# A change to a kernel

A Trainium2 kernel in raw Bass. Each change is traced through the code before it is run; then its result is given, and at the end why.

## The inputs

From the reference program:

~~~python
D_MODEL = 2048
BATCH = 1
SEQ = 512
DEPTH = 1
CHUNK = 64
W_A = D_MODEL // 2
W_B = D_MODEL // 2
D_MIX = W_A + W_B
H_A = 8
D_K = W_A // H_A
D_V = W_A // H_A
CONV_WIDTH = 31
N_IN = 4 * W_A + 3 * W_B
EPS = 1e-6
LB_FLOOR = 1e-30
kernel_name = "hgrn2_conformer_hybrid_trunk"
_drawn_inputs = setup_inputs
def setup_inputs(seed: int = 0) -> dict:
    key = jax.random.key(seed)
    ks = jax.random.split(key, 12)
    f32 = jnp.float32
    x = jax.random.normal(ks[0], (BATCH, SEQ, D_MODEL), f32)
    pre_norm_g = 1.0 + 0.05 * jax.random.normal(ks[1], (DEPTH, D_MODEL), f32)
    post_norm_g = 1.0 + 0.05 * jax.random.normal(ks[2], (DEPTH, D_MODEL), f32)
    w_in = jax.random.normal(ks[3], (DEPTH, D_MODEL, N_IN), f32) * D_MODEL ** -0.5
    lb_logits = 0.5 * jax.random.normal(ks[4], (DEPTH, W_A), f32)
    hg_norm_g = 1.0 + 0.05 * jax.random.normal(ks[5], (DEPTH, D_V), f32)
    dw_kernel = jax.random.normal(ks[6], (DEPTH, CONV_WIDTH, W_B), f32) * CONV_WIDTH ** -0.5
    dw_bias = 0.02 * jax.random.normal(ks[7], (DEPTH, W_B), f32)
    conv_ln_g = 1.0 + 0.05 * jax.random.normal(ks[8], (DEPTH, W_B), f32)
    conv_ln_b = 0.02 * jax.random.normal(ks[9], (DEPTH, W_B), f32)
    w_out = jax.random.normal(ks[10], (DEPTH, D_MIX, D_MODEL), f32) * D_MIX ** -0.5
    return {"x": x, "pre_norm_g": pre_norm_g, "post_norm_g": post_norm_g, "w_in": w_in,
            "lb_logits": lb_logits, "hg_norm_g": hg_norm_g, "dw_kernel": dw_kernel,
            "dw_bias": dw_bias, "conv_ln_g": conv_ln_g, "conv_ln_b": conv_ln_b, "w_out": w_out}
def setup_inputs(seed=0):
    import zlib
    import numpy as np
    out = dict(_drawn_inputs(seed))
    spreads = {}
    factors = {'dw_bias': 3.836, 'conv_ln_g': 2.777, 'conv_ln_b': 7.651}
    for name, (base, spread) in spreads.items():
        noise = np.random.default_rng([zlib.crc32(name.encode()), seed]).standard_normal(out[name].shape)
        drawn = base * np.exp(spread * noise) if base else spread * noise
        out[name] = __import__('jax').numpy.asarray(drawn.astype(out[name].dtype))
    for name, factor in factors.items():
        out[name] = (out[name] * factor).astype(out[name].dtype)
    return out
~~~

## The kernel

This version passes the check below. Parts that the changes do not touch are left out, as marked.

~~~python
from contextlib import ExitStack
import concourse.bass as bass
from concourse import mybir
def build_layer(nc, x, pre_norm_g, post_norm_g, w_in, lb_logits, hg_norm_g, dw_kernel, dw_bias,
                conv_ln_g, conv_ln_b, w_out, out):
    fp32, fp32r, i8 = mybir.dt.float32, mybir.dt.float32r, mybir.dt.int8
    ALU, ACT, AX = mybir.AluOpType, mybir.ActivationFunctionType, mybir.AxisListType
    ds = bass.ds
    P = 128
    _, T, D = x.shape
    W_A = lb_logits.shape[1]
    W_B = dw_bias.shape[1]
    TAPS = dw_kernel.shape[1]
    H = W_A // P
    J = W_B // P
    KT = D // P
    HK = KT // 2
    TT = T // P
    UW = HK * P
    RING = 4
    EPS, LB_FLOOR = 1e-6, 1e-30
    Q_SCALE = float(P) ** -0.5
    LN2_50 = 34.657359027997264
    WARM = 20
# ... lines 25 to 31 stand in the diff
        vals_now = [("V",) + step for step in V_STEPS[4 * (j - 1):4 * j]]
        UNITS += conv + vals_now if j == J - 1 else [unit for both in zip(conv, vals_now) for unit in both]
    N_HEAD = len(UNITS)
    UNIT_AT = {unit: n for n, unit in enumerate(UNITS)}
# ... lines 36 to 40 left out
    CHUNKS = D // 512
    OUT_U = (W_A + W_B) // (2 * P)
    N_FAST = N_OUT + OUT_U
    HU = OUT_U // 2
    STEPS = [("P1", u) for u in range(HU)] + [("C", 0)] + [("P2", u) for u in range(HU)] + [("P5", u) for u in range(HU)]
    for at, kind in enumerate(("P6", "P7", "P3", "P4")):
# ... lines 47 to 55 left out
        kind, u = step
        low, high = u, HU + u
# ... lines 58 to 61 left out
    SIDE = {step: i for i, step in enumerate([step for step in STEPS if step[0] in ("P5", "P6", "P7", "P3")])}
    SIDES = 3
# ... lines 64 to 72 left out
    def v_load_of(kind, u):
# ... lines 74 to 95 stand in the diff
        for s, k in enumerate(counts):
            TAPS_AT.setdefault(first + s, []).append((j, w, w + k))
# ... lines 98 to 104 left out
    RUN, GROUP = 8, 32
    GROUPS = P // GROUP
    MID_W = [GROUP - RUN * (i + 1) for i in range(3)]
# ... lines 108 to 118 left out
    with ctx:
        def sb(name, shape, dt=fp32):
            return ctx.enter_context(nc.sbuf_tensor(name, shape, dt))
        def sems(names):
            return [ctx.enter_context(nc.semaphore(n)) for n in names.split()]
        h_hi = sb("h_hi", [P, KT * T], fp32r)
        h_lo = sb("h_lo", [P, KT * T], fp32r)
        w_raw = sb("w_raw", [P, RING * UW])
        w_hi = sb("w_hi", [P, RING * UW], fp32r)
        w_lo = sb("w_lo", [P, RING * UW], fp32r)
        mix = sb("mix", [P, KT * T])
        gates = sb("gates", [P, J * T])
        work = sb("work", [P, 20 * T + HALF])
        def part(n, k=1):
# ... lines 133 to 140 left out
        sq_hi = w_hi[:, sq_slot * UW:sq_slot * UW + T]
        sq_lo = w_hi[:, sq_slot * UW + T:sq_slot * UW + 2 * T]
# ... lines 143 to 150 stand in the diff
        pair_c21 = part(16, 2)
        sides = sb("sides", [P, 2 * SIDES * T], fp32r)
        side_hi = [sides[:, 2 * r * T:(2 * r + 1) * T] for r in range(SIDES)]
        side_lo = [sides[:, (2 * r + 1) * T:(2 * r + 2) * T] for r in range(SIDES)]
# ... lines 155 to 168 left out
        par3 = par[:, 0:NPAR * J].rearrange("p (n j) -> p n j", j=J)
        HGC = NPAR * J
        tap = sb("tap", [P, 2 * (TAPS + 1)])
# ... lines 172 to 176 left out
        ssq = sb("ssq", [P, TT * CHUNKS])
        rst = sb("rst", [P, 2 * TT])
# ... lines 179 to 182 left out
        def bank(n, k=1):
            return banks[:, n * 512:(n + k) * 512]
# ... lines 185 to 191 stand in the diff
        raw_in = sems("raw_in0 raw_in1 raw_in2 raw_in3")
        (hi_done, lo_done, unit_done) = sems("hi_done lo_done unit_done")
        (pool_c, ident_ready, masks_ready, par_t, par_ready, lb_v, lb_s) = sems(
            "pool_c ident_ready masks_ready par_t par_ready lb_v lb_s")
        (gain_t, gain_col, eps_ready, x_ss, x_rst, x_scaled, x_tr, x_hi, x_lo, x_sq, x_ln) = sems(
# ... lines 197 to 202 stand in the diff
        (gate_taken, gate_s, gate_ls, gate_sig, gate_ready) = sems(
# ... lines 204 to 211 stand in the diff
            "lev_d lev_e lev_ready kdec_e kdec_ready qdec_e qdec_ready ebl_ready")
        (lev_done, vals_ready, kt_done, kt_taken, probs_done) = sems(
            "lev_done vals_ready kt_done kt_taken probs_done")
        (st_done, st_v, o_done, osq_done, osq_hi, norm_done, rs_s, on_done, head_done) = sems(
            "st_done st_v o_done osq_done osq_hi norm_done rs_s on_done head_done")
        (mhi_done, mlo_done, y_mm, y_taken, y_sq, y_ssum, y_rs, y_out) = sems(
            "mhi_done mlo_done y_mm y_taken y_sq y_ssum y_rs y_out")
# ... lines 219 to 229 left out
        def after(t, i, blocks=TT):
# ... lines 231 to 236 left out
        EARLY, LATE = slice(0, T // 2), slice(T // 2, T)
# ... lines 238 to 248 left out
        def out_parts(tt):
            w = 512 if tt == TT - 1 else D
            return [(a, a + w) for a in range(0, D, w)]
        def run_pairs(m):
# ... lines 253 to 264 stand in the diff
        def by_head(t):
            return t.rearrange("p (a k) -> p a k", k=P)
# ... lines 267 to 274 left out
        def _(sp):
            def load_unit(n, slot, src, width):
                sp.dma_start(w_raw[:, slot * UW:(slot + 1) * UW].rearrange("p (k c) -> p k c", c=width),
                             src.rearrange("(k p) c -> p k c", p=P)).then_inc(raw_in[slot], 16)
            def in_unit(n, slot, half, col):
# ... lines 280 to 288 stand in the diff
            def conv_load(n):
                if n in V_RAW:
# ... lines 291 to 297 left out
                    else:
                        name, j, half = UNITS[n]
# ... lines 300 to 306 stand in the diff
                if tt < 2:
                    for half in range(2):
                        a, b = half * UW, (half + 1) * UW
                        sp.dma_start(mix[:, tt * D + a:tt * D + b], x[0, tt * P:(tt + 1) * P, a:b]).then_inc(x_in[2 * tt + half], 16)
                else:
                    sp.dma_start(mix[:, tt * D:(tt + 1) * D], x[0, tt * P:(tt + 1) * P, :]).then_inc(x_in[2 + tt], 16)
# ... lines 313 to 365 left out
        def _(pool):
# ... lines 367 to 401 left out
            def v_lo_unit(n, u):
# ... lines 403 to 434 stand in the diff
                else:
                    pool.wait_ge(v_added[u], V_LANDED[kind] - 16)
                if kind == "P6":
# ... lines 438 to 443 stand in the diff
                            accum_op=ALU.add).then_inc(v_added[u], 16)
# ... lines 445 to 447 left out
            for n in range(RING, N_HEAD):
# ... lines 449 to 455 left out
                if n == 12:
# ... lines 457 to 464 stand in the diff
            for n in (N_FAST, N_FAST + 1):
# ... lines 466 to 489 left out
        def _(act):
            A = nc.scalar.activation
            def hi_unit(n, slot, q, first=False, squares=None, raw=None):
                raw = slot if raw is None else raw
                act.wait_ge(raw_in[raw], 16 * (q + 1))
                if squares is not None:
                    act.wait_ge(norm_done, squares)
                if not first:
                    act.wait_ge(unit_done, n - RING + 1)
                a = slice(slot * UW, (slot + 1) * UW)
                A(w_hi[:, a], w_raw[:, raw * UW:(raw + 1) * UW], ACT.Copy).then_inc(hi_done, 1)
# ... lines 501 to 508 left out
            def x_root(tt, sums):
                act.wait_ge(x_ss, sums)
                A(rst[:, tt:tt + 1], ssq[:, tt:tt + 1], ACT.Ln, scale=1.0 / D, bias=EPSB).then_inc(x_ln, 1)
                act.wait_ge(x_ln, tt + 1)
                A(rst[:, tt:tt + 1], rst[:, tt:tt + 1], ACT.Exp, scale=-0.5).then_inc(x_rst, 1)
            def x_stats_halves(tt):
                for half in range(2):
                    act.wait_ge(x_in[2 * tt + half], 16)
                    A(gates[:, half * UW:(half + 1) * UW], mix[:, tt * D + half * UW:tt * D + (half + 1) * UW], ACT.Square,
                      accum_out=ssq[:, 4 + 2 * tt + half:5 + 2 * tt + half]).then_inc(x_sq, 1)
                act.wait_ge(x_sq, 2 * tt + 2)
                A(ssq[:, tt:tt + 1], ssq[:, 4 + 2 * tt:5 + 2 * tt], ACT.Identity,
                  bias=ssq[:, 5 + 2 * tt:6 + 2 * tt]).then_inc(x_ss, 1)
                x_root(tt, tt + 1)
# ... lines 523 to 531 stand in the diff
                x_hi_part(0, k)
            hi_unit(2, 2, 0, first=True)
            for k in range(4, 12):
                x_hi_part(0, k)
# ... lines 536 to 546 stand in the diff
            A(lbw[:, 0:H], lbw[:, 0:H], ACT.Exp).then_inc(lb_s, 1)
# ... lines 548 to 550 left out
            def v_hi_unit(n, kind, u):
# ... lines 552 to 555 left out
                else:
                    r = V_RAW[n]
                    act.wait_ge(v_third, u + 1) if kind == "P7" else act.wait_ge(raw_in[r % RING], 16 * (r // RING + 1))
                    src = v_raw(kind, u)
# ... lines 560 to 571 stand in the diff
                unit = UNITS[n] if n < N_HEAD else None
# ... lines 573 to 589 left out
                if s >= 2 and UNITS[s - 2][0] == "UG" and UNITS[s - 2][2] == 1:
                    act.wait_ge(ug_taken, UNITS[s - 2][1] + 1)
                    A(glu, glu, ACT.Exp).then_inc(glu_ready, 1)
# ... lines 593 to 600 stand in the diff
                    act.wait_ge(vacc_done, j - 1)
                A((t1, t2)[j % 2], mix[:, (H + j) * T:(H + j + 1) * T], ACT.Square).then_inc(csq_done, 1)
# ... lines 603 to 669 left out
            def late(g, u, first, last=False):
                if u == 0:
# ... lines 672 to 674 left out
                    A(sgate, bank(1), ACT.Copy).then_inc(gate_taken, 1)
# ... lines 676 to 682 stand in the diff
                    act.wait_ge(gate_ls, g + 1)
                    A(t4, t4, ACT.Exp).then_inc(gate_sig, 1)
# ... lines 685 to 722 left out
            def mix_hi(at):
                m = MIX_AT[at]
                act.wait_ge(unit_done, N_OUT - 1 if at < HK else N_OUT)
                if m < H:
                    act.wait_ge(head_done, m + 1)
                else:
                    act.wait_ge(ln_v, 7 * (m - H + 1))
                A(h_hi[:, at * T:(at + 1) * T], mix[:, m * T:(m + 1) * T], ACT.Copy).then_inc(mhi_done, 1)
            squares = [0]
            def square(c, tt, y):
                if squares[0]:
                    act.wait_ge(y_sq, squares[0])
# ... lines 735 to 824 left out
        def _(dve):
            V = nc.vector
            V.memset(epsb[:], EPS).then_inc(eps_ready, 1)
# ... lines 828 to 837 stand in the diff
                                       ALU.mult, ALU.subtract).then_inc(x_lo, 1)
            dve.wait_ge(ident_ready, 1)
            V.tensor_copy(ones_r[:, :], ones[:, :])
# ... lines 841 to 855 stand in the diff
            V.tensor_copy(par[:, :], bank(2)[:, 0:NPAR * J + 1]).then_inc(par_ready, 1)
# ... lines 857 to 871 left out
            def conv_taps(j, r, a, b):
                acc = bank(2 + r)
                tp = tap[:, r * (TAPS + 1):(r + 1) * (TAPS + 1)]
# ... lines 875 to 889 stand in the diff
                    V.tensor_tensor(lnr, lnr, y, ALU.add).then_inc(ysum_done, 1)
            def finish_conv(j, r, s):
# ... lines 892 to 921 stand in the diff
                if before[0] == "U" and before[2] == 1:
                    j, r = before[1], before[1] % 2
# ... lines 924 to 951 stand in the diff
                    y = mix[:, (H + j) * T:(H + j + 1) * T]
# ... lines 953 to 1135 left out
            for u in range(HEAD_U):
# ... lines 1137 to 1143 stand in the diff
                if u >= 6:
# ... lines 1145 to 1154 left out
                head_rest(h, False)
            def mix_lo(at):
                m = MIX_AT[at]
                dve.wait_ge(mhi_done, at + 1)
                a = slice(at * T, (at + 1) * T)
                V.tensor_tensor(h_lo[:, a], mix[:, m * T:(m + 1) * T], h_hi[:, a].bitcast(fp32), ALU.subtract).then_inc(mlo_done, 1)
            def take_y(c, tt, y, src):
                V.tensor_tensor(y, src, gates[:, c * 512:(c + 1) * 512], ALU.mult).then_inc(y_taken, 1)
            def sum_sides(n, at):
                i, k = SUM_PARTS[at]
# ... lines 1165 to 1273 left out
        def _(pe):
# ... lines 1275 to 1280 left out
            pe.wait_ge(gain_in, 16)
# ... lines 1282 to 1288 stand in the diff
                    if mark and k % 4 == 3:
                        ins.then_inc(x_tr, 1)
            def half_products(n, th, part, k0, k1):
                b, half = n // 2, n % 2
                v = slice(th * T // 2, (th + 1) * T // 2)
# ... lines 1294 to 1300 stand in the diff
                        if part == 1:
                            pe.wait_ge(x_lo, KT * th + kt + 1)
                    ins = mm(bank(b)[:, v], w, h, start=part == 0 and kt == 0, stop=part == 2 and kt == KT - 1)
                return ins
            pe.wait_ge(gain_col, 1)
# ... lines 1306 to 1330 stand in the diff
                    pe.wait_ge(x_lo, KT + 4)
# ... lines 1332 to 1342 left out
            def project(n, slot, half, b):
                pe.wait_ge(lo_done, n + 1)
                for k in range(HK):
# ... lines 1346 to 1373 stand in the diff
                            ah, al = side_hi[r][:, a], side_lo[r][:, a]
                        w = slice(slot * UW + k * 512, slot * UW + (k + 1) * 512)
                        first, last = u == 0 and k == 0, u == HU - 1 and k == 1
                        mm(bank(b + n), ah, w_hi[:, w], start=first, stop=False)
                        mm(bank(b + n), ah, w_lo[:, w], start=False, stop=False)
                        ins = mm(bank(b + n), al, w_hi[:, w], start=False, stop=last)
                ins.then_inc(unit_done, 1)
# ... lines 1381 to 1472 left out
            with pe.Fori(2, H) as h:
                head(h, False, False)
            def out_products(slot_n, s, tt, first, last):
                for k in range(2):
                    a = slice((2 * s + k) * T + tt * P, (2 * s + k) * T + (tt + 1) * P)
                    w = slice(slot_n * UW + k * 512, slot_n * UW + (k + 1) * 512)
                    o = bank(tt)
                    mm(o, h_hi[:, a], w_hi[:, w], start=first and k == 0, stop=False)
                    mm(o, h_hi[:, a], w_lo[:, w], start=False, stop=False)
                    ins = mm(o, h_lo[:, a], w_hi[:, w], start=False, stop=last and k == 1)
                return ins
            for s in range(OUT_U):
                n = N_OUT + s
                slot(H - 1, s, False, last=True)
# ... lines 1487 to 1497 left out
            for m, (kind, u) in enumerate(STEPS[:-len(LAST_C)]):
# ... lines 1499 to 1508 left out
                if u == 0 and kind in ("P5", "P7"):
# ... lines 1510 to 1516 stand in the diff
                    pe.wait_ge(fast_lo, m - 1)
# ... lines 1518 to 1521 left out
def kernel(**inputs):
# ... lines 1523 to 1527 left out
    for name in _INS:
        a = np.ascontiguousarray(inputs[name])
        arrays[f"in_{name}"] = a
        args.append(nc.dram_tensor(f"in_{name}", a.shape, mybir.dt.from_np(a.dtype), kind="ExternalInput").ap())
# ... lines 1532 to 1536 left out
~~~

## The check

Each version is built for the chip and then run in the instruction-level simulator with its race detector on. The run must end, and the outputs must be finite and agree with the reference within bounds. A version can fail by a data race, a semaphore race, a deadlock, NaN or inf, wrong values, a read of memory that it has not written, or a refusal by the build. The simulator fills memory that was never written with NaN and refuses most reads of bytes that still belong to an earlier tile.

## Change 1, to the kernel above

~~~diff
--- before.py
+++ after.py
@@ -25,7 +25,7 @@
     FIRST = (0, 2, 1, 3)
     AHEAD = 2
     HEAD_U = 8
-    V_STEPS = [(kind, u) for kind in ("P1", "P2", "P5", "P6", "P7", "P3", "P4") for u in range(KT // 4)]
+    V_STEPS = [(kind, u) for kind in ("P1", "P2", "P5", "P7", "P6", "P3", "P4") for u in range(KT // 4)]
     UNITS = [("UG", 0, 0), ("UG", 0, 1), ("U", 0, 0), ("U", 0, 1)]
     for j in range(1, J):
         conv = [(name, j, half) for name in ("UG", "U") for half in range(2)]
@@ -74,22 +74,21 @@
         return {"P1": (u, COL_V), "P2": (KT // 4 + u, COL_V), "P7": (u, COL_V), "P3": (KT // 4 + u, COL_V2)}[kind]
     def v_added_to(kind, u):
         return {"P5": (u, COL_V), "P6": (KT // 4 + u, COL_V2), "P4": (KT // 4 + u, COL_V)}[kind]
+    V_X, OUT_X = ("P1", "P5", "P6", "P4"), ("P1", "P5", "P7", "P4")
     V_LANDED = {"P5": 16, "P6": 32, "P4": 48}
-    V_SIDE = {step: i for i, step in enumerate([step for step in V_STEPS if step[0] in ("P5", "P6", "P7", "P3")])}
-    V_SUMS = [("P5", part, u) for part in range(3) for u in range(KT // 4)]
-    V_SUMS += [(kind, part, u) for kind in ("P6", "P7", "P3") for u in range(KT // 4) for part in range(2)]
-    V_SUM_DONE = {done: i + 1 for i, done in enumerate(V_SUMS)}
-    V_SUMS_AFTER = {}
-    for i, done in enumerate(V_SUMS):
-        V_SUMS_AFTER.setdefault(i + 8 if done[0] == "P5" else
-                                UNIT_AT["V", done[0], done[2]] - 6 + done[1], []).append(done)
+    V_SIDE = {step: i for i, step in enumerate([step for step in V_STEPS if step[0] in ("P5", "P7", "P6", "P3")])}
+    S_LANDED = {"P5": 48, "P7": 48, "P6": 80, "P3": 80}
+    S_ADDS_AFTER = {8: ("first", "minus", 16), 9: ("then", "minus", 16), 12: ("then", "late_high_hi", 32),
+                    13: ("first", "early_low_hi", 32), 15: ("then", "late_high_lo", 48), 17: ("first", "early_low_lo", 48),
+                    30: ("then", "late_high_hi", 64), 33: ("then", "late_high_lo", 80),
+                    38: ("first", "early_high_hi", 64), 41: ("first", "early_high_lo", 80)}
     ADDS_AFTER = {}
     for u in range(KT // 4):
-        ADDS_AFTER[10 + 2 * u] = ("P5", u)
+        ADDS_AFTER[(10, 11, 14, 16)[u]] = ("P5", u)
         ADDS_AFTER[UNIT_AT["V", "P5", u] + 1] = ("P6", u)
-        ADDS_AFTER[UNIT_AT["V", "P7", u] + 3] = ("P4", u)
+        ADDS_AFTER[UNIT_AT["V", "P6", u] + 2] = ("P4", u)
     BSUM_AFTER = {8 + u: u for u in range(KT // 4)}
-    V_JOINED = {"c11": 2, "u2": 4, "u4": 6, "u3": 10, "c12": 12, "c21": 14}
+    V_JOINED = {"P2": 2, "P5": 4, "P7": 8, "P6": 14, "P3": 16, "P4": 18}
     TAPS_AT = {}
     def share_taps(j, first, counts):
         w = 0
@@ -143,8 +142,8 @@
         PADW = TAPS - 1 + T
         apad = [work[:, 10 * T + r * PADW:10 * T + (r + 1) * PADW] for r in range(2)]
         glu = kdec
-        v_first = [work[:, u * T:(u + 1) * T] for u in range(HU)]
-        v_then = [work[:, (HU + u) * T:(HU + u + 1) * T] for u in range(HU)]
+        v_first, v_then, v_minus = work[:, 0:HU * T], work[:, HU * T:2 * HU * T], mix[:, 0:HU * T]
+        V_SUM = {"P5": v_then, "P7": v_first, "P6": v_then, "P3": v_first}
         v_bsum = [gates[:, 2 * u * T:2 * (u + 1) * T] for u in range(HU)]
         pair_c11, pair_c22 = part(0, 2), part(2, 2)
         bsum = [part(4 + 2 * u, 2) for u in range(HU)]
@@ -185,7 +184,7 @@
         def x_pair(th, k):
             return bank(2 + (k // 2) % 6)[:, (k % 2) * 2 * P:(k % 2 + 1) * 2 * P]
         def h_pair(h, th, k):
-            return h[:, k * T + th * 2 * P:k * T + (th + 1) * 2 * P]
+            return h[:, (th * KT + k) * 2 * P:(th * KT + k + 1) * 2 * P]
         LV0, LV1, XB, OB = bank(4), bank(5), bank(6), bank(7)
         (gain_in, par_in, res_in, stored) = sems("gain_in par_in res_in stored")
         x_in = sems("x_in0a x_in0b x_in1a x_in1b x_in2 x_in3")
@@ -197,6 +196,7 @@
             "gain_t gain_col eps_ready x_ss x_rst x_scaled x_tr x_hi x_lo x_sq x_ln")
         (ug_s, ug_taken, glu_ready, u_taken, gb_taken, tap_ready, tap_done, ysum_done) = sems(
             "ug_s ug_taken glu_ready u_taken gb_taken tap_ready tap_done ysum_done")
+        (x_scaled3, x_part, x_bias) = sems("x_scaled3 x_part x_bias")
         (mean_done, cen_done, csq_done, vacc_done, var_done, lnr_s) = sems(
             "mean_done cen_done csq_done vacc_done var_done lnr_s")
         (ln_x, ln_v, ln_s, ln_sig) = sems("ln_x ln_v ln_s ln_sig")
@@ -204,8 +204,8 @@
             "gate_taken gate_s gate_ls gate_sig gate_ready")
         (hc_ready, f_s, f_v, f_la, key_ready, q_taken) = sems(
             "hc_ready f_s f_v f_la key_ready q_taken")
-        (v_summed, v_side_his, v_side_los, v_third, v_kept, v_joined) = sems(
-            "v_summed v_side_his v_side_los v_third v_kept v_joined")
+        (v_turned, v_first_in, v_then_in, v_side_his, v_side_los, v_third, v_kept, v_joined, y_kept) = sems(
+            "v_turned v_first_in v_then_in v_side_his v_side_los v_third v_kept v_joined y_kept")
         v_in = sems("v_in0 v_in1 v_in2 v_in3")
         v_added = sems("v_added0 v_added1 v_added2 v_added3")
         (lev_d, lev_e, lev_ready, kdec_e, kdec_ready, qdec_e, qdec_ready, ebl_ready) = sems(
@@ -253,12 +253,15 @@
             return [(2 * m * r, m * r) for r in range(P // (2 * m))]
         def x_tr_count(th, k):
             return k // 4 + 1 if th == 0 else KT // 4 + k // 4 + 1
-        def early(i, h):
-            return h[:, i * T:(i + 2) * T].rearrange("p (k t) -> p k t", k=2)[:, :, EARLY]
-        def later(i, h):
-            return h[:, i * T:(i + 2) * T].rearrange("p (k t) -> p k t", k=2)[:, :, LATE]
-        def of_side(t):
-            return t.rearrange("p (k t) -> p k t", k=2)
+        def quarter(h, th, half):
+            return h[:, (th * KT + half * HK) * 2 * P:(th * KT + (half + 1) * HK) * 2 * P]
+        def tokens(h, kt):
+            return h.rearrange("p (two k t) -> p k two t", two=2, k=KT)[:, kt, :, :]
+        def both_halves(t):
+            return t.rearrange("p (two t) -> p two t", two=2)
+        def token_tile(h, kt, tt):
+            at = (tt // 2 * KT + kt) * 2 * P + tt % 2 * P
+            return h[:, at:at + P]
         def v_block(row, col, n):
             heads = mix[:, col * H // 2 * T:(col + 1) * H // 2 * T].rearrange("p (a c k) -> p c a k", a=H // 2, c=TT)
             return heads[:, 2 * row + n, :, :]
@@ -280,9 +283,10 @@
                 load_unit(n, slot, w_in[0, half * UW:(half + 1) * UW, ds(col, P)], P)
             def first_loads():
                 for at, n in enumerate(FIRST):
+                    if at == RING - 1:
+                        x_load(2)
+                        x_load(3)
                     in_unit(n, n, n % 2, (COL_UG, COL_U)[n // 2])
-                    if at >= 2:
-                        x_load(at)
                 par_loads()
             def v_rows(block):
                 return slice(2 * P * block, 2 * P * (block + 1))
@@ -300,7 +304,7 @@
                         in_unit(n, r % RING, half, (COL_UG if name == "UG" else COL_U) + j * P)
                 if n in BSUM_AFTER:
                     u = BSUM_AFTER[n]
-                    sp.wait_ge(x_ss, 4)
+                    sp.wait_ge(x_ss, 3)
                     sp.dma_start(v_bsum[u].rearrange("p (k c) -> p k c", c=512),
                                  w_in[0, v_rows(u), ds(COL_V2, 512)].rearrange("(k p) c -> p k c", p=P)).then_inc(v_in[u], 16)
             def x_load(tt):
@@ -403,32 +407,22 @@
                 pool.wait_ge(hi_done, n + 1)
                 a = slice(n % RING * UW, (n % RING + 1) * UW)
                 g.tensor_tensor(w_lo[:, a], v_bsum[u], w_hi[:, a].bitcast(fp32), ALU.subtract).then_inc(lo_done, 1)
-            def v_sum(kind, step, u):
-                lo, hi, to = 2 * u, KT // 2 + 2 * u, v_first[u] if kind in ("P5", "P6") else v_then[u]
-                if step:
-                    pool.wait_ge(v_summed, V_SUM_DONE[kind, step - 1, u])
-                to = of_side(to)
-                if kind == "P5":
-                    if step == 0:
-                        pool.wait_ge(x_lo, 2 * KT)
-                        pool.wait_ge(par_t, 1)
-                        ins = g.tensor_tensor(to, later(lo, h_hi).bitcast(fp32), later(hi, h_hi).bitcast(fp32), ALU.subtract)
-                    elif step == 1:
-                        ins = g.tensor_tensor(to, to, later(lo, h_lo).bitcast(fp32), ALU.add)
-                    else:
-                        ins = g.tensor_tensor(to, to, later(hi, h_lo).bitcast(fp32), ALU.subtract)
-                elif step == 0:
-                    src, minus = {"P6": (early(lo, h_hi), v_first[u]), "P7": (later(hi, h_hi), v_first[u]),
-                                  "P3": (early(hi, h_hi), v_first[u])}[kind]
-                    if kind in ("P6", "P3"):
-                        pool.wait_ge(v_side_los, V_SIDE["P5" if kind == "P6" else "P7", u] + 1)
-                    if kind == "P7":
-                        pool.wait_ge(v_summed, V_SUM_DONE["P6", 1, u])
-                    ins = g.tensor_tensor(to, src.bitcast(fp32), of_side(minus), ALU.subtract)
-                else:
-                    src = {"P6": early(lo, h_lo), "P7": later(hi, h_lo), "P3": early(hi, h_lo)}[kind]
-                    ins = g.tensor_tensor(to, to, src.bitcast(fp32), ALU.add)
-                ins.then_inc(v_summed, 1)
+            def v_add_tokens(to, what, landed):
+                dst, sem = (v_first, v_first_in) if to == "first" else (v_then, v_then_in)
+                src = v_minus if what == "minus" else quarter(
+                    h_hi if what.endswith("hi") else h_lo, what.startswith("late"), "high" in what).bitcast(fp32)
+                if landed == 16:
+                    pool.wait_ge(v_turned, 3)
+                elif landed == 64:
+                    pool.wait_ge(v_turned, 4 if to == "then" else 5)
+                if landed > 16:
+                    pool.wait_ge(sem, landed - 16)
+                g.dma_start(dst, src, accum_op=ALU.add).then_inc(sem, 16)
+            def v_side_rest(kind, u):
+                i = V_SIDE[kind, u]
+                pool.wait_ge(v_side_his, i + 1)
+                g.tensor_tensor(side_lo[i % SIDES], V_SUM[kind][:, u * T:(u + 1) * T],
+                                side_hi[i % SIDES].bitcast(fp32), ALU.subtract).then_inc(v_side_los, 1)
             def v_add_weights(kind, u):
                 if kind == "P5":
                     pool.wait_ge(v_in[u], 16)
@@ -438,6 +432,7 @@
                     pool.wait_ge(lo_done, UNIT_AT["V", "P5", u] + 1)
                 if kind == "P4":
                     pool.wait_ge(v_third, u + 1)
+                    pool.wait_ge(lo_done, UNIT_AT["V", "P6", u] + 1)
                 block, col = v_added_to(kind, u)
                 g.dma_start(v_bsum[u].rearrange("p (k c) -> p k c", c=512),
                             w_in[0, 2 * P * block:2 * P * (block + 1), ds(col, 512)].rearrange("(k p) c -> p k c", p=P),
@@ -457,8 +452,10 @@
                     g.memset(probs, 0.0).then_inc(masks_ready, 1)
                 if n in ADDS_AFTER:
                     v_add_weights(*ADDS_AFTER[n])
-                for done in V_SUMS_AFTER.get(n, ()):
-                    v_sum(*done)
+                if UNITS[n][1:] in V_SIDE:
+                    v_side_rest(*UNITS[n][1:])
+                if n in S_ADDS_AFTER:
+                    v_add_tokens(*S_ADDS_AFTER[n])
             with pool.Fori(N_HEAD // RING, N_FAST // RING) as i:
                 for s in range(RING):
                     lo_unit(RING * i + s, s, s)
@@ -523,9 +520,19 @@
             def x_hi_part(th, k):
                 act.wait_ge(x_tr, x_tr_count(th, k))
                 A(h_pair(h_hi, th, k), x_pair(th, k), ACT.Copy, scale=gcol[:, k:k + 1]).then_inc(x_hi, 1)
+            def x_stats_shared(tt):
+                for half, a, b in ((0, tt * D, tt * D + UW), (1, tt * D + UW, tt * D + UW + 3 * UW // 4)):
+                    act.wait_ge(x_in[2 * tt + half], 16)
+                    A(gates[:, half * UW:half * UW + b - a], mix[:, a:b], ACT.Square,
+                      accum_out=ssq[:, 4 + 2 * tt + half:5 + 2 * tt + half]).then_inc(x_sq, 1)
+                act.wait_ge(x_sq, 2 * tt + 2)
+                act.wait_ge(x_bias, 2)
+                A(rst[:, tt:tt + 1], ssq[:, 5 + 2 * tt:6 + 2 * tt], ACT.Ln, scale=1.0 / D, bias=ssq[:, 9:10]).then_inc(x_ln, 1)
+                act.wait_ge(x_ln, tt + 1)
+                A(rst[:, tt:tt + 1], rst[:, tt:tt + 1], ACT.Exp, scale=-0.5).then_inc(x_rst, 1)
             act.wait_ge(eps_ready, 1)
             x_stats_halves(0)
-            x_stats_halves(1)
+            x_stats_shared(1)
             hi_unit(0, 0, 0, first=True)
             act.wait_ge(gain_col, 1)
             for k in range(4):
@@ -536,11 +543,15 @@
             hi_unit(1, 1, 0, first=True)
             for k in range(12, KT):
                 x_hi_part(0, k)
-            hi_unit(3, 3, 0, first=True)
             act.wait_ge(x_in[5], 16)
             A(gates[:, D:2 * D], mix[:, 3 * D:4 * D], ACT.Square, accum_out=ssq[:, 3:4]).then_inc(x_ss, 1)
-            x_root(2, 4)
-            x_root(3, 4)
+            x_root(2, 3)
+            x_root(3, 3)
+            hi_unit(3, 3, 0, first=True)
+            act.wait_ge(x_rst, 4)
+            for half in range(2):
+                a = mix[:, 3 * D + half * UW:3 * D + (half + 1) * UW]
+                A(a, a, ACT.Copy, scale=rst[:, 3:4]).then_inc(x_scaled3, 1)
             for k in range(KT):
                 x_hi_part(1, k)
             act.wait_ge(lb_v, 1)
@@ -560,12 +571,32 @@
                 A(w_hi[:, n % RING * UW:(n % RING + 1) * UW], src, ACT.Copy).then_inc(hi_done, 1)
             def v_side_rounded(kind, u):
                 i = V_SIDE[kind, u]
-                act.wait_ge(v_summed, V_SUM_DONE[kind, 2 if kind == "P5" else 1, u])
+                act.wait_ge(v_then_in if kind in ("P5", "P6") else v_first_in, S_LANDED[kind])
                 if i >= SIDES:
                     act.wait_ge(unit_done, UNIT_AT[("V",) + V_STEPS[8 + i - SIDES]] + 1)
-                A(side_hi[i % SIDES], (v_first if kind in ("P5", "P6") else v_then)[u], ACT.Copy).then_inc(v_side_his, 1)
+                A(side_hi[i % SIDES], V_SUM[kind][:, u * T:(u + 1) * T], ACT.Copy).then_inc(v_side_his, 1)
+            def v_turn(s):
+                late_low_hi, late_low_lo = (quarter(h, 1, 0).bitcast(fp32) for h in (h_hi, h_lo))
+                if s == 4:
+                    act.wait_ge(x_lo, 2 * KT)
+                    act.wait_ge(par_t, 1)
+                    A(v_first, late_low_hi, ACT.Copy, scale=-1.0).then_inc(v_turned, 1)
+                if s == 5:
+                    A(v_minus, late_low_lo, ACT.Copy, scale=-1.0).then_inc(v_turned, 1)
+                if s == 6:
+                    A(v_then, late_low_hi, ACT.Copy, scale=-1.0).then_inc(v_turned, 1)
+                if s == 27:
+                    act.wait_ge(v_first_in, 48)
+                    act.wait_ge(v_side_los, 4)
+                    A(v_then, v_first, ACT.Copy).then_inc(v_turned, 1)
+                if s == 36:
+                    act.wait_ge(v_then_in, 80)
+                    act.wait_ge(v_side_los, 8)
+                    A(v_first, v_then, ACT.Copy, scale=-1.0).then_inc(v_turned, 1)
             def v_keep(kind, row, col):
                 act.wait_ge(unit_done, UNIT_AT["V", kind, 3] + 1)
+                act.wait_ge(v_first_in, 16)
+                act.wait_ge(v_then_in, 16)
                 for n in range(2):
                     A(v_block(row, col, n), by_head(bank(4 + n)), ACT.Copy).then_inc(v_kept, 1)
             for n in range(2, N_HEAD + 2):
@@ -593,8 +624,13 @@
                 if before == ("V", "P1", 3):
                     v_keep("P1", 0, 0)
                     v_keep("P1", 1, 0)
-                if before == ("V", "P5", 3):
-                    v_keep("P5", 0, 1)
+                v_turn(s)
+                if s >= 2 and UNITS[s - 2][0] == "UG" and UNITS[s - 2][2] == 1:
+                    j, r = UNITS[s - 2][1], UNITS[s - 2][1] % 2
+                    if j >= 2:
+                        act.wait_ge(tap_done, TAPS * (j - 1))
+                        A(mix[:, (H + j - 2) * T:(H + j - 1) * T], bank(2 + r), ACT.Copy).then_inc(y_kept, 1)
+                    A(tap[:, r * (TAPS + 1):(r + 1) * (TAPS + 1)], par3[:, 0:TAPS + 1, j], ACT.Copy).then_inc(tap_ready, 1)
             def ln_square(j):
                 act.wait_ge(cen_done, J)
                 if j >= 2:
@@ -676,7 +712,7 @@
                     act.wait_ge(gate_taken, g + 1)
                     softplus_of_abs(sgate, t4, gate_s, 3 * g)
                 if u == 1:
-                    act.wait_ge(v_joined, V_JOINED["c21"])
+                    act.wait_ge(v_joined, V_JOINED["P4"])
                     if not first:
                         act.wait_ge(o_done, g)
                     A(vals, mix[:, ds(g * T, T)], ACT.Copy).then_inc(vals_ready, 1)
@@ -828,10 +864,12 @@
             V.memset(apad[0][:, 0:TAPS - 1], 0.0)
             V.memset(apad[1][:, 0:TAPS - 1], 0.0)
             def x_scale(tt):
+                for half in range(2):
+                    x_scale_half(tt, half)
+            def x_scale_half(tt, half):
                 dve.wait_ge(x_rst, tt + 1)
-                for half in range(2):
-                    a = mix[:, tt * D + half * UW:tt * D + (half + 1) * UW]
-                    V.tensor_scalar(a, a, rst[:, tt:tt + 1], None, ALU.mult).then_inc(x_scaled, 1)
+                a = mix[:, tt * D + half * UW:tt * D + (half + 1) * UW]
+                V.tensor_scalar(a, a, rst[:, tt:tt + 1], None, ALU.mult).then_inc(x_scaled, 1)
             def x_lo_part(th, k):
                 dve.wait_ge(x_hi, KT * th + 2 * (k // 2) + 2)
                 V.scalar_tensor_tensor(h_pair(h_lo, th, k), x_pair(th, k), gcol[:, k:k + 1], h_pair(h_hi, th, k).bitcast(fp32),
@@ -841,15 +879,26 @@
             dve.wait_ge(gain_t, 1)
             V.tensor_copy(gcol, bank(0)[:, 0:KT]).then_inc(gain_col, 1)
             dve.wait_ge(gain_col, 1)
-            x_scale(0)
+            x_scale_half(0, 0)
+            dve.wait_ge(x_sq, 3)
+            V.tensor_scalar(ssq[:, 9:10], ssq[:, 6:7], 1.0 / D, EPS, ALU.mult, ALU.add).then_inc(x_bias, 1)
+            dve.wait_ge(x_in[3], 16)
+            last = mix[:, 2 * D - UW // 4:2 * D]
+            V.tensor_tensor_reduce(gates[:, 2 * D - UW // 4:2 * D], last, last, scale=1.0, scalar=0.0,
+                                   op0=ALU.mult, op1=ALU.add, accum_out=ssq[:, 8:9]).then_inc(x_part, 1)
+            dve.wait_ge(x_part, 1)
+            dve.wait_ge(x_bias, 1)
+            V.tensor_scalar(ssq[:, 9:10], ssq[:, 8:9], 1.0 / D, ssq[:, 9:10], ALU.mult, ALU.add).then_inc(x_bias, 1)
+            x_scale_half(0, 1)
             x_scale(1)
-            for k in range(KT):
+            for k in range(12):
                 x_lo_part(0, k)
             dve.wait_ge(x_in[4], 16)
             V.tensor_tensor_reduce(gates[:, 0:D], mix[:, 2 * D:3 * D], mix[:, 2 * D:3 * D], scale=1.0, scalar=0.0,
                                    op0=ALU.mult, op1=ALU.add, accum_out=ssq[:, 2:3]).then_inc(x_ss, 1)
+            for k in range(12, KT):
+                x_lo_part(0, k)
             x_scale(2)
-            x_scale(3)
             for k in range(KT):
                 x_lo_part(1, k)
             dve.wait_ge(par_t, 1)
@@ -875,15 +924,17 @@
                 for w in range(a, b):
                     src = apad[r][:, w:w + T]
                     if w == 0:
+                        if j >= 2:
+                            dve.wait_ge(y_kept, j - 1)
                         V.tensor_scalar(acc, src, tp[:, 0:1], tp[:, TAPS:TAPS + 1], ALU.mult, ALU.add).then_inc(tap_done, 1)
                     else:
                         dve.wait_ge(tap_done, TAPS * j + w)
-                        dst = acc if w < TAPS - 1 else mix[:, ds((H + j) * T, T)]
+                        dst = mix[:, (H + j) * T:(H + j + 1) * T] if w == TAPS - 1 and j >= J - 2 else acc
                         V.scalar_tensor_tensor(dst, src, tp[:, w:w + 1], acc, ALU.mult, ALU.add).then_inc(tap_done, 1)
-            def add_to_sum(j, first):
+            def add_to_sum(j):
                 dve.wait_ge(tap_done, TAPS * (j + 1))
-                y = mix[:, ds((H + j) * T, T)]
-                if first:
+                y = bank(2 + j % 2) if j < J - 2 else mix[:, (H + j) * T:(H + j + 1) * T]
+                if j == 0:
                     V.tensor_copy(lnr, y).then_inc(ysum_done, 1)
                 else:
                     dve.wait_ge(ysum_done, j)
@@ -892,30 +943,27 @@
                 a, b = ((11, 17), (17, 23), (23, 27), (27, TAPS))[s]
                 conv_taps(j, r, a, b)
                 if s == 3:
-                    add_to_sum(j, False)
+                    add_to_sum(j)
             def v_third_sum(u):
                 r = V_RAW[UNIT_AT["V", "P7", u]]
                 dve.wait_ge(raw_in[r % RING], 16 * (r // RING + 1))
                 dve.wait_ge(v_added[u], V_LANDED["P6"])
                 V.tensor_tensor(v_raw("P7", u), v_bsum[u], v_raw("P7", u), ALU.subtract).then_inc(v_third, 1)
-            def v_side_rest(kind, u):
-                i = V_SIDE[kind, u]
-                dve.wait_ge(v_side_his, i + 1)
-                V.tensor_tensor(side_lo[i % SIDES], (v_first if kind in ("P5", "P6") else v_then)[u],
-                                side_hi[i % SIDES].bitcast(fp32), ALU.subtract).then_inc(v_side_los, 1)
-            def v_join(kind, b, out, pair, joins=0, op=ALU.add):
+            def v_join(kind, out, pair, joins=0, minus=False, less=False):
+                b = 4 if kind in V_X else 6
                 dve.wait_ge(unit_done, UNIT_AT["V", kind, 3] + 1)
                 if joins:
                     dve.wait_ge(v_joined, joins)
                 for n in range(2):
-                    V.tensor_tensor(v_block(*out, n), by_head(bank(b + n)), v_block(*pair, n), op).then_inc(v_joined, 1)
+                    product, sofar = by_head(bank(b + n)), v_block(*pair, n)
+                    if less:
+                        product, sofar = sofar, product
+                    V.tensor_tensor(v_block(*out, n), product, sofar, ALU.subtract if minus else ALU.add).then_inc(v_joined, 1)
             C11, C12, C21, C22 = (0, 0), (0, 1), (1, 0), (1, 1)
             for s in range(2, N_HEAD):
                 before = UNITS[s - 1]
                 if s + 3 < N_HEAD and UNITS[s + 3][:2] == ("V", "P7"):
                     v_third_sum(UNITS[s + 3][2])
-                if s + 2 < N_HEAD and UNITS[s + 2][1:] in V_SIDE:
-                    v_side_rest(*UNITS[s + 2][1:])
                 if before[0] == "UG" and before[2] == 1:
                     dve.wait_ge(ug_s, 3 * (before[1] + 1))
                     V.scalar_tensor_tensor(glu, bank(0), 0.0, glu, ALU.min, ALU.subtract).then_inc(ug_taken, 1)
@@ -924,28 +972,27 @@
                     dve.wait_ge(glu_ready, j + 1)
                     dve.wait_ge(unit_done, s)
                     V.tensor_tensor(apad[r][:, TAPS - 1:], bank(1), glu, ALU.mult).then_inc(u_taken, 1)
-                    V.tensor_copy(tap[:, r * (TAPS + 1):(r + 1) * (TAPS + 1)], par3[:, 0:TAPS + 1, j]).then_inc(tap_ready, 1)
                     dve.wait_ge(u_taken, j + 1)
                     dve.wait_ge(tap_ready, j + 1)
                 if before == ("V", "P2", 3):
                     dve.wait_ge(v_kept, 2)
-                    v_join("P2", 6, C11, C11)
+                    v_join("P2", C11, C11)
+                if before == ("V", "P5", 3):
+                    dve.wait_ge(v_kept, 4)
+                    v_join("P5", C12, C21)
+                if before == ("V", "P7", 3):
+                    v_join("P7", C22, C12, V_JOINED["P5"])
+                    v_join("P7", C21, C21)
                 if before == ("V", "P6", 3):
-                    dve.wait_ge(v_kept, 4)
-                    v_join("P6", 6, C21, C21, op=ALU.subtract)
-                    dve.wait_ge(v_kept, 6)
-                    dve.wait_ge(v_joined, V_JOINED["u2"])
-                    for n in range(2):
-                        V.tensor_tensor(v_block(*C12, n), v_block(*C12, n), v_block(*C21, n), ALU.add).then_inc(v_joined, 1)
-                if before == ("V", "P7", 3):
-                    v_join("P7", 4, C22, C12, V_JOINED["u4"])
-                    v_join("P7", 4, C21, C21)
+                    v_join("P6", C22, C22, V_JOINED["P7"], minus=True)
+                    v_join("P6", C12, C12, minus=True)
+                    v_join("P6", C21, C21, minus=True, less=True)
                 if before == ("V", "P3", 3):
-                    v_join("P3", 6, C12, C12)
+                    v_join("P3", C12, C12, V_JOINED["P6"])
                 for j, a, b in TAPS_AT.get(s, ()):
                     conv_taps(j, j % 2, a, b)
                     if b == TAPS:
-                        add_to_sum(j, j == 0)
+                        add_to_sum(j)
             def centre():
                 dve.wait_ge(mean_done, 1)
                 for j in range(J):
@@ -1137,7 +1184,7 @@
                 if u < 4:
                     finish_conv(J - 1, 1, u)
                 if u == 0:
-                    v_join("P4", 4, C21, C21, V_JOINED["u3"], ALU.subtract)
+                    v_join("P4", C21, C21, V_JOINED["P6"])
                 own(0, u, True)
                 if u == 5:
                     centre()
@@ -1282,7 +1329,9 @@
             nc.tensor.transpose(bank(0)[:, 0:KT], grow, ident[0:KT, 0:KT]).then_inc(gain_t, 1)
             def x_transposes(th, tt, k0, k1, mark):
                 for k in range(k0, k1):
-                    if k % HK == 0:
+                    if k % HK == 0 and tt == 3:
+                        pe.wait_ge(x_scaled3, k // HK + 1)
+                    elif k % HK == 0:
                         pe.wait_ge(x_scaled, 2 * tt + k // HK + 1)
                     ins = nc.tensor.transpose(x_pair(th, k)[:, (tt % 2) * P:(tt % 2 + 1) * P],
                                               mix[:, tt * D + k * P:tt * D + (k + 1) * P], ident[:, :])
@@ -1294,7 +1343,7 @@
                 for k in range(k0, k1):
                     kt = half * HK + k
                     w = (w_lo if part == 2 else w_hi)[:, n * UW + k * P:n * UW + (k + 1) * P]
-                    h = (h_lo if part == 1 else h_hi)[:, kt * T:(kt + 1) * T][:, v]
+                    h = h_pair(h_lo if part == 1 else h_hi, th, kt)
                     if n < 2:
                         if part == 0:
                             pe.wait_ge(x_hi, KT * th + kt + 1)
@@ -1306,25 +1355,29 @@
             x_transposes(0, 0, 0, 12, False)
             keep_warm(WARM // 4)
             x_transposes(0, 1, 0, 12, True)
-            for half in range(2):
-                pair = (half, half + 2)
-                for k in (0, 4):
-                    for n in pair:
-                        pe.wait_ge(hi_done, FIRST.index(n) + 1)
-                        half_products(n, 0, 0, k, k + 4)
-                if half == 0:
-                    pe.wait_ge(x_lo, 4)
-                    x_transposes(0, 0, 12, KT, False)
-                    x_transposes(0, 1, 12, KT, True)
-                for k in range(HK):
-                    for n in pair:
-                        half_products(n, 0, 1, k, k + 1)
-                for n in pair:
-                    pe.wait_ge(lo_done, FIRST.index(n) + 1)
-                    half_products(n, 0, 2, 0, HK)
-            for k0 in range(0, 12, 4):
-                x_transposes(1, 2, k0, k0 + 4, False)
-                x_transposes(1, 3, k0, k0 + 4, True)
+            for k in (0, 4):
+                for n in (0, 2):
+                    pe.wait_ge(hi_done, FIRST.index(n) + 1)
+                    half_products(n, 0, 0, k, k + 4)
+            pe.wait_ge(x_lo, 4)
+            x_transposes(0, 0, 12, KT, False)
+            x_transposes(0, 1, 12, KT, True)
+            for k in range(HK):
+                for n in (0, 2):
+                    half_products(n, 0, 1, k, k + 1)
+            for n in (0, 2):
+                pe.wait_ge(lo_done, FIRST.index(n) + 1)
+                half_products(n, 0, 2, 0, HK)
+            for n in (1, 3):
+                pe.wait_ge(hi_done, FIRST.index(n) + 1)
+                half_products(n, 0, 0, 0, HK)
+                half_products(n, 0, 1, 0, HK)
+                if n == 3:
+                    for k0 in range(0, 12, 4):
+                        x_transposes(1, 2, k0, k0 + 4, False)
+                        x_transposes(1, 3, k0, k0 + 4, True)
+                pe.wait_ge(lo_done, FIRST.index(n) + 1)
+                half_products(n, 0, 2, 0, HK)
             for n in range(RING):
                 half_products(n, 1, 0, 0, HK)
                 if n == 0:
@@ -1346,28 +1399,29 @@
                     kt = half * HK + k
                     wh = w_hi[:, slot * UW + k * P:slot * UW + (k + 1) * P]
                     wl = w_lo[:, slot * UW + k * P:slot * UW + (k + 1) * P]
-                    hh, hl = h_hi[:, kt * T:(kt + 1) * T], h_lo[:, kt * T:(kt + 1) * T]
-                    mm(bank(b), wh, hh, start=kt == 0, stop=False)
-                    mm(bank(b), wh, hl, start=False, stop=False)
-                    ins = mm(bank(b), wl, hh, start=False, stop=kt == KT - 1)
+                    hh, hl, o = tokens(h_hi, kt), tokens(h_lo, kt), both_halves(bank(b))
+                    mm(o, wh, hh, start=kt == 0, stop=False)
+                    mm(o, wh, hl, start=False, stop=False)
+                    ins = mm(o, wl, hh, start=False, stop=kt == KT - 1)
                 ins.then_inc(unit_done, 1)
             def value_products(kind, u, n):
                 pe.wait_ge(lo_done, n + 1)
                 if (kind, u) in V_SIDE:
                     pe.wait_ge(v_side_los, V_SIDE[kind, u] + 1)
-                if u == 0 and kind in ("P5", "P7"):
-                    pe.wait_ge(v_kept, {"P5": 4, "P7": 6}[kind])
-                if u == 0 and kind in ("P6", "P3", "P4"):
-                    pe.wait_ge(v_joined, V_JOINED[{"P6": "c11", "P3": "u2", "P4": "u3"}[kind]])
-                block_products(kind, u, n % RING, V_SIDE)
-            def block_products(kind, u, slot, sides_of):
-                b = 4 if kind in ("P1", "P5", "P7", "P4") else 6
+                if u == 0 and kind == "P5":
+                    pe.wait_ge(v_kept, 4)
+                if u == 0 and kind in ("P7", "P6", "P3", "P4"):
+                    pe.wait_ge(v_joined, V_JOINED[{"P7": "P2", "P6": "P5", "P3": "P7", "P4": "P6"}[kind]])
+                block_products(kind, u, n % RING, V_SIDE, V_X, token_tile)
+            def mixed_tile(h, at, tt):
+                return h[:, at * T + tt * P:at * T + (tt + 1) * P]
+            def block_products(kind, u, slot, sides_of, in_x, tile_of):
+                b = 4 if kind in in_x else 6
                 for n in range(2):
                     for k in range(2):
                         if kind in ("P1", "P2", "P4"):
                             at, tt = 2 * u + k + (0 if kind == "P1" else KT // 2), n + (2 if kind == "P4" else 0)
-                            a = slice(at * T + tt * P, at * T + (tt + 1) * P)
-                            ah, al = h_hi[:, a], h_lo[:, a]
+                            ah, al = tile_of(h_hi, at, tt), tile_of(h_lo, at, tt)
                         else:
                             r = sides_of[kind, u] % SIDES
                             a = slice(k * 2 * P + n * P, k * 2 * P + (n + 1) * P)
@@ -1510,7 +1564,7 @@
                     pe.wait_ge(kept, {"P5": 2, "P7": 3}[kind])
                 if u == 0 and kind in ("P6", "P3", "P4"):
                     pe.wait_ge(joined, JOINED[{"P6": "c11", "P3": "u2", "P4": "u3"}[kind]])
-                block_products(kind, u, m % RING, SIDE)
+                block_products(kind, u, m % RING, SIDE, OUT_X, mixed_tile)
             for tt in range(TT):
                 for kind, s in LAST_C:
                     m = AT[kind, s]
~~~

### Trace

Step 1. The hunks, in order.
- V_STEPS: P7 now precedes P6.
- Tables: V_X, OUT_X, V_SIDE, S_LANDED, S_ADDS_AFTER, ADDS_AFTER and V_JOINED are new or reordered.
- v_first and v_then become 4T blocks of `work`. v_minus is `mix[:, 0:2048]`.
- h_pair: token-half-major layout of h_hi and h_lo.
- Semaphores: x_scaled3, x_part, x_bias, v_turned, v_first_in, v_then_in and y_kept added, v_summed removed.
- Helpers quarter, tokens, both_halves and token_tile added.
- SP: x loads moved, bsum loads wait `x_ss` 3.
- Pool: token sums by accumulating DMA, side_lo on Pool.
- ACT: shared statistics of tile 1, scaling of tile 3, v_turn, y copies, tap copies.
- DVE: x scaling reordered, conv result left in banks 2/3, joins rewritten.
- PE: new order of the first products, new operand views, new bank waits, tile_of argument.

Step 2. Unit positions. J=8 and KT=16. The V units are P1 5..11, P2 13..19, P5 21..27, P7 29..35, P6 37..43, P3 45..51 in steps of two, and P4 56..59. ADDS_AFTER keys are 10, 11, 14, 16, then 22..28, then 39, 41, 43, 45. None collide.

Step 3. Are the sums right? Let A11 be early low, A12 early high, A21 late low, A22 late high.
- v_then = -A21 + A22 at 48 (P5).
- v_first = -A21 + A11 at 48 (P7).
- v_then = v_first + A22 at 80 (P6).
- v_first = -v_then + A12 at 80 (P3).

The weights are B11+B12 for P5, B12+B22 for P7 (bsum at 32 minus B11), B11+B12+B22 for P6, B22 for P3, and all four for P4.

Joins: C12=P5+P1. C22=P7+C12, C21=P7+P1. Then C22=P6-C22, C12=P6-C12, C21=C21-P6. Then C12+=P3, C21+=P4. Expanding, C22=P6-P7-P5-P1 = A21B12+A22B22, C12=A11B12+A12B22, C21=A21B11+A22B21. The signs hold; `less=True` swaps the operands as needed.

Step 4. Join counts: P2 2, P5 4, P7 two joins 8, P6 three joins 14, P3 16, P4 18, matching V_JOINED. Banks 4/5 serve P1, P5, P6, P4; banks 6/7 serve P2, P7, P3. PE waits: P5 on `v_kept` 4, P7 on joined 2, P6 on 4, P3 on 8, P4 on 14. Each is the last reader of the bank pair. ACT makes four `v_kept` increments.

Step 5. DMA sums. Can an accumulate meet another writer? `pool.wait_ge(sem, landed - 16)` serialises each chain. The first ones wait `v_turned` 3, the restarts 4 and 5. ACT at s=27 overwrites v_then after `v_side_los` 4, so P5's readers are done. At s=36 it overwrites v_first after `v_side_los` 8 and `v_then_in` 80. The sources in h are complete, since ACT waited `x_lo` 32 at s=4.

Step 6. v_minus lies over tile 0 of x and over C11/C21. Tile 0's transposes are finished once x_lo reaches 32. v_keep waits for both DMAs, `v_first_in` 16 and `v_then_in` 16, before writing.

Step 7. Is there a cycle between ACT and Pool? The loop's relation of n to s is left out; the range to N_HEAD+2 and AHEAD=2 suggest s=n-2. Then (P5,3) is rounded at s=25, Pool finishes its rest at 27, and ACT waits for it at s=27. Pool 30 needs s=27. (P7,3): s=33, Pool 35, ACT s=36. P6's first rounding at s=35 needs Pool 33. P3's at s=43 needs Pool 41. All point backward.

Step 8. bsum: v_third at DVE s=26..32 wants `v_added` 32, issued at Pool 22..28. P4's add waits `v_third` and P6's `lo_done`, which Pool raised at 37+2u, before 39+2u. No read of the old sum remains.

Step 9. Statistics. x_sq goes 1, 2, 3, 4. DVE waits 3 for ssq column 6, then column 9 = ss/D+EPS, then adds column 8 after `x_part` 1 and `x_bias` 1. ACT takes Ln of column 7 with bias column 9 after `x_bias` 2. Columns split 1024+768+256=2048. `ssq` has 16 columns. x_ss now ends at 3: ACT, DVE, ACT. The wait for 1 cannot be met by DVE, whose increment follows x_rst 1. Gates 3840:4096 is written by DVE and later by ACT; ACT passed x_rst 2 through x_bias 2, after x_part. bsum loads then wait all three.

Step 10. Tile 3 is scaled by ACT after `x_rst` 4, and PE waits x_scaled3 1 and 2. Tile 2 waits x_scaled 5 and 6. PE's new order: n=1 part 1 waits x_lo up to 16, so banks 2..7 are free when the second token half's transposes start inside n=3. DVE's tile 2 sum follows x_lo 12, needing only x_hi 12. ACT's hi_unit order stays 0, 2, 1, 3, as FIRST demands. Bank 1 keeps its open group; the transposes use other banks.

Step 11. Layout. h_pair's offset (th*16+k)*256 ends at 8192, the tensor's width. tokens gives [P,2,256] for the moving operand and both_halves gives it for the output, 512 columns in one bank. token_tile gives (tt//2*16+kt)*256+tt%2*128, agreeing. A quarter is 2048 wide and unit u takes 512, two kt of 256, as the side index `k * 2 * P + n * P` expects. `h.rearrange` is called on the tensor itself rather than on a slice; no printed line settles it, though tensors are ordinarily viewable so. The output phase keeps mixed_tile with OUT_X.

Step 12. Conv in banks 2/3. Can ACT's copy of bank 2+r meet DVE's `add_to_sum(j-2)` read? Both wait `tap_done` 31*(j-1), and the Trainium skill's PSUM page says two engines reading one bank collide too. But at the same s ACT has first waited `ug_taken` j+1. DVE issues that at s=8j-1, in its FIFO after the previous channel's sum, provided the taps of j-2 end by then. They start near 8(j-2)+4, and the next channel's start near 8(j-1)+4=8j-4, so 8j-1 lies later. The table's calls are left out, yet tap_done's count forces that sequence. For j=2: copy at s=16, ug_taken at DVE 15, taps of 0 from s=4.

Step 13. DVE's first tap of j waits `y_kept` j-1, so the copy precedes the overwrite; j=7 waits 6, the copy at ACT s=55. Channels 6 and 7 write mix directly. centre follows y_kept 6. Only one PSUM input per DVE instruction.

Step 14. tap is written by ACT after `tap_done` 31*(j-1), so channel j-2's readers are gone; DVE waits `tap_ready` j+1. par3 was filled by DVE before ug_taken 1.

Step 15. v_then is now written from s=6 rather than mid-loop. Early users of work[4T:8T] are in left-out lines; ACT's `par_t` wait covers parameter staging. Whether left-out lines still name early, later or of_side cannot be seen.

Step 16. No fault was found. The riskiest access is the ACT read of banks 2/3 beside the DVE sum, closed by `act.wait_ge(ug_taken, UNITS[s - 2][1] + 1)`. The forecast is a pass, with residual doubt over that tap schedule and the unseen early users of work.

Verdict before the run: it passes the check (chance of passing: 77 in 100).

### Result

The version failed with a data race.

~~~text
RaceCondition: Single-core race (core 0)
WRITE(h_hi) without proper synchronization with prior op READ(h_hi) which is PE instruction #3083, but this WRITE is only synchronized with PE instructions through #3080.
Prior Instruction I-5664 :  PE Matmult out=[dt.float32@banks_set+512:[[4096, 128], [1, 512]]] in=[dt.float32r@h_hi_set+2048:[[8192, 128], [4096, 2], [1, 256]], dt.float32r@w_lo_set+3072:[[4096, 128], [1, 128]]] start_tensor_calc=False stop_tensor_calc=False tile_size=(128, 128) tile_position=(0, 0) 
Current Instruction I-1584 : ACT Activation wait:S[head_done]>=5 out=[dt.float32r@h_hi_set+2048:[[8192, 128], [1, 512]]] in=[dt.float32@mix_set+2048:[[8192, 128], [1, 512]], 0, 1, 0] func=ActivationFunctionType.Copy  update:S[mhi_done]++1
~~~

## Trying a fix

The write is `mix_hi(4)`: columns 2048 to 2559 of h_hi, `head_done` 5. The read is `project` at slot 3, half 1, k=0, so kt=8: w_lo starts at 3072 and h_hi gives columns 2048 and 6144, 256 each. `mix_hi` waits for `unit_done` N_OUT-1 if at < HK. Under the old layout the last unit, N_OUT-1, read only from column 4096 up. The change's `h_pair` and `tokens` layout makes half 1 read 2048:4096 and 6144:8192. ACT is synchronized with PE only through #3080; that unit's third matmul is #3083. So tiles 4 to 7 need count N_OUT; only 0 to 3 may keep N_OUT-1. Correcting this wait keeps the new layout. `mix_lo` follows through `mhi_done`, so h_lo, with the same slip, is covered too.

~~~diff
--- before.py
+++ after.py
@@ -759,5 +759,5 @@
             def mix_hi(at):
                 m = MIX_AT[at]
-                act.wait_ge(unit_done, N_OUT - 1 if at < HK else N_OUT)
+                act.wait_ge(unit_done, N_OUT - 1 if at < HK // 2 else N_OUT)
                 if m < H:
                     act.wait_ge(head_done, m + 1)
~~~

Tiles 4 to 7 now wait until the last projection has finished reading both halves; tiles 0 to 3 lie in columns 0:2048, which half 1 never touches. No semaphore count changes. The risk is a cycle, if ACT issues `mix_hi(4)` before something that PE needs for unit N_OUT-1; that order is left out, but likely falls in the last head, after that unit's weights. A further race in the output phase may have been hidden. Chance of passing: 83 in 100.

The patched version passed the check.

The run confirms that count N_OUT orders the write at tile 4; the patched version was not run on a chip. The patch cures the fault and keeps the layout, giving up an overlap of tiles 4 and 5 with the last projection unit. "only 0 to 3 may keep N_OUT-1" is too narrow: tiles 8 to 11, at 4096:6144, are read by half 0, and could take the earlier count. The cycle weighed from left-out lines did not appear.

## Why change 1 failed

A wait for `unit_done` to reach N_OUT-1 says nothing of the last unit's reads: an at-least wait orders only what its count includes. Before the change, the split of the columns at 4096 protected these lines. The Trainium skill's architecture page says engines run in parallel unless a semaphore orders them, so a chip could feed overwritten data to the matmul.

The trace in hindsight. Step 11 checked the new layout only for the projection, the value products and the token sums, and closed the rest with "The output phase keeps mixed_tile with OUT_X". It took matching reads and writes within the output phase as enough. No step visited `mix_hi`, printed in full, whose `at < HK` guard depends on which columns half 1 reads. Step 11's own offset formula, set beside `at * T`, shows the overlap.

Step 12's formula was also loose at its end: for j=7 `ug_taken` is issued at s=54, not 8j-1=55. Where the taps start is set by table calls that are left out, so the order it claimed rests on lines that are not printed; the passing run reported no race there.

Step 16 ranked the bank 2/3 copy as the main risk. The patched version leaves those lines as they are and passed. The unseen early users of `work` gave no failure there either.

To carry over. When a change reorders the columns of a buffer that a later phase reuses, recompute the byte ranges at every later write, and check that each partial wait, such as one split on `at < HK`, still covers the reads of those new ranges.
